# A change to a kernel

A Trainium2 kernel in raw Bass. Each change is traced through the code before it is run; then its result is given, and at the end why.

## The inputs

From the reference program:

~~~python
D_MODEL = 1024
BATCH = 1
SEQ = 2048
DEPTH = 1
CHUNK = 64
Q_BLOCK = 128
D_MIX = D_MODEL
D_ATTN = D_MIX // 2
D_RWKV = D_MIX - D_ATTN
DH_A = 64
DV_A = 2 * DH_A
H_A = D_ATTN // DV_A
ROT_DIM = DH_A // 4
ROPE_THETA = 500000.0
QK_NORM_EPS = 1e-6
SUBLN_EPS = 1e-5
RWKV_HEAD = 64
H_R = D_RWKV // RWKV_HEAD
DECAY_LORA = 64
AAA_LORA = 64
GATE_LORA = 128
LN_X_EPS = 64e-5
RWKV_COLS = 3 * D_RWKV + DECAY_LORA + AAA_LORA + GATE_LORA
D_IN = 3 * D_ATTN + RWKV_COLS
N_GROUPS = 4
EXPERTS_PER_GROUP = 8
N_EXPERTS = N_GROUPS * EXPERTS_PER_GROUP
TOP_K = 2
D_EXPERT = 512
MOE_BLOCK = 128
NORM_EPS = 1e-6
kernel_name = 'hymba_diffattn_rwkv7_hmoe_block'
_drawn_inputs = setup_inputs
def setup_inputs(seed: int = 0) -> dict:
    key = jax.random.key(seed)
    ks = iter(jax.random.split(key, 32))
    f32 = jnp.float32
    L = DEPTH
    nrm = lambda shape, sc: jax.random.normal(next(ks), shape, f32) * sc
    uni = lambda shape, lo, hi: jax.random.uniform(next(ks), shape, f32, lo, hi)
    return {
        'x': nrm((BATCH, SEQ, D_MODEL), 1.0),
        'ln1_g': 1.0 + nrm((L, D_MODEL), 0.02),
        'w_in': nrm((L, D_MODEL, D_IN), D_MODEL ** -0.5),
        'q_norm_g': 1.0 + nrm((L, DH_A), 0.02),
        'k_norm_g': 1.0 + nrm((L, DH_A), 0.02),
        'lambda_q1': nrm((L, DH_A), 0.1),
        'lambda_k1': nrm((L, DH_A), 0.1),
        'lambda_q2': nrm((L, DH_A), 0.1),
        'lambda_k2': nrm((L, DH_A), 0.1),
        'subln_g': 1.0 + nrm((L, DV_A), 0.02),
        'shift_mu': uni((L, RWKV_COLS), 0.0, 1.0),
        'w0': uni((L, D_RWKV), -6.5, -1.5),
        'w_lora_up': nrm((L, DECAY_LORA, D_RWKV), 0.1),
        'a0': nrm((L, D_RWKV), 0.1),
        'a_lora_up': nrm((L, AAA_LORA, D_RWKV), AAA_LORA ** -0.5),
        'g_lora_up': nrm((L, GATE_LORA, D_RWKV), GATE_LORA ** -0.5),
        'k_k': 0.85 + nrm((L, D_RWKV), 0.02),
        'k_a': 1.0 + nrm((L, D_RWKV), 0.02),
        'r_k': nrm((L, D_RWKV), 0.1),
        'ln_x_g': 1.0 + nrm((L, D_RWKV), 0.02),
        'ln_x_b': nrm((L, D_RWKV), 0.02),
        'w_out': nrm((L, D_MIX, D_MODEL), D_MIX ** -0.5),
        'ln2_g': 1.0 + nrm((L, D_MODEL), 0.02),
        'w_router_group': nrm((L, D_MODEL, N_GROUPS), D_MODEL ** -0.5),
        'b_router_group': nrm((L, N_GROUPS), 0.01),
        'w_router_expert': nrm((L, D_MODEL, N_EXPERTS), D_MODEL ** -0.5),
        'b_router_expert': nrm((L, N_EXPERTS), 0.01),
        'w_exp_gate': nrm((L, N_EXPERTS, D_MODEL, D_EXPERT), D_MODEL ** -0.5),
        'w_exp_up': nrm((L, N_EXPERTS, D_MODEL, D_EXPERT), D_MODEL ** -0.5),
        'w_exp_down': nrm((L, N_EXPERTS, D_EXPERT, D_MODEL), D_EXPERT ** -0.5),
    }
def setup_inputs(seed=0):
    import zlib
    import numpy as np
    out = dict(_drawn_inputs(seed))
    spreads = {}
    factors = {'k_norm_g': 8.992,
     'lambda_q1': 64.0,
     'w_lora_up': 2.739,
     'a0': 2.672,
     'k_k': 10.58,
     'k_a': 3.524,
     'ln_x_g': 9.498,
     'ln_x_b': 3.942,
     'b_router_group': 18.569,
     'b_router_expert': 13.527,
     'q_norm_g': 2.687,
     'lambda_k2': 3.045,
     'subln_g': 4.393,
     'ln2_g': 3.472}
    for name, (base, spread) in spreads.items():
        noise = np.random.default_rng([zlib.crc32(name.encode()), seed]).standard_normal(out[name].shape)
        drawn = base * np.exp(spread * noise) if base else spread * noise
        out[name] = __import__('jax').numpy.asarray(drawn.astype(out[name].dtype))
    for name, factor in factors.items():
        out[name] = (out[name] * factor).astype(out[name].dtype)
    return out
~~~

## The kernel

This version passes the check below. Parts that the changes do not touch are left out, as marked.

~~~python
from contextlib import ExitStack
import concourse.bass as bass
from concourse import mybir
import numpy as np
F32 = mybir.dt.float32
I32 = mybir.dt.int32
U32 = mybir.dt.uint32
ACT = mybir.ActivationFunctionType
ALU = mybir.AluOpType
AX = mybir.AxisListType.X
P = 128
D = 1024
S = 2048
KC = D // P
GT = 256
# ... lines 16 to 21 left out
NPAIR = 4
C = 64
# ... lines 24 to 31 left out
NB = 2 * S // BT + 2 * NE
# ... lines 33 to 43 left out
    def sb(self, name, shape, dt=F32):
        return self.ctx.enter_context(self.nc.sbuf_tensor(f"{self.tag}_{name}", shape, dt))
# ... lines 46 to 67 left out
for _p in range(NPAIR):
# ... lines 69 to 75 left out
for _p in range(NPAIR):
# ... lines 77 to 89 left out
def project(nc, io, dr, first_head):
    with ExitStack() as ctx:
# ... lines 92 to 96 left out
        ident = m.sb("ident", [P, P])
# ... lines 98 to 133 left out
        s_first = m.sem("first")
# ... lines 135 to 142 left out
        s_xs = m.sem("xs")
# ... lines 144 to 165 left out
        s_act = m.sem("act")
        s_dve = m.sem("dve")
# ... lines 168 to 183 left out
        def _(sp):
# ... lines 185 to 189 left out
            sp.dma_start(ident[:, :], io["c_ident"]).then_inc(s_first, 16)
# ... lines 191 to 242 left out
        def _(pe):
# ... lines 244 to 246 left out
            def transpose_x(g, t):
                pe.wait_ge(s_xs, XT * g + t + 1)
                pe.wait_ge(s_xnT, XT * g + t + 1)
                for k in range(KC):
                    ins = pe.transpose(tp[:, k, :], xt[:, t, k * P:(k + 1) * P], ident[:, :])
                ins.then_inc(s_tp, 1)
            def group(g, half):
                pe.wait_ge(s_xnT, XT * g + XT + 1)
                na = nd = 0
                for j, (kind, i) in enumerate(MAIN):
# ... lines 257 to 272 left out
                    for what, p in AUX_A[j]:
# ... lines 274 to 279 left out
                        elif what == "a":
                            pe.wait_ge(s_mixed, RT * g + 3)
                            lhs, rhs = loras[64:128, 0, cs], lo[64:128, 0, :]
                        elif what == "g":
                            pe.wait_ge(s_sig, g + 1)
                            lhs, rhs = loras[:, 1, cs], lot[:, 1, :]
                        elif what == "kk":
# ... lines 287 to 304 left out
        def _(act):
# ... lines 306 to 320 left out
            ch = Count(s_act, 0, XT)
# ... lines 322 to 326 left out
            with act.Fori(0, NG) as g:
                ch = Count(s_act, g + 1, XT)
                na = 0
                for j, (kind, i) in enumerate(MAIN):
# ... lines 331 to 334 left out
                    elif kind == "qk":
# ... lines 336 to 360 left out
                    for what, p in AUX_A[j]:
# ... lines 362 to 366 left out
                        elif what == "a":
                            ins = act.activation(za[:, 1, :], src, ACT.Tanh, bias=ncol[:, 4 + p:5 + p], scale=0.5)
                        elif what == "g":
                            act.wait_ge(o_g, 64 * g + 16 * p + 16)
                            ins = act.activation(gout[:, :], src, ACT.Copy)
                        elif what == "kk":
# ... lines 373 to 379 left out
        def _(dve):
# ... lines 381 to 398 left out
            def group(g, half):
                ch = Count(s_dve, g, 2 * RT - 14 + 4 * 7 + 8 * 3)
# ... lines 401 to 403 left out
                for j, (kind, i) in enumerate(MAIN):
# ... lines 405 to 428 left out
                    for what, p in AUX_A[j]:
                        ready = NA * g + ORDER_A.index((what, p)) + 3
                        if what == "kk":
# ... lines 432 to 442 left out
                            for x, left in enumerate((za[:, 1, :], kmod[:, :])):
                                at = 2 + (x if p < NPAIR // 2 else 1 - x)
# ... lines 445 to 508 left out
def attention_steps():
    steps = []
    for k in range(NU + LAG + 3):
# ... lines 512 to 526 left out
        if 0 <= k - LAG - 3 < NU:
            u = k - LAG - 3
            t, s = UNITS[u]
            steps += [("values", u)] + ([("out", t)] if u == last_unit(t) else [])
    return steps
def attend(nc, io, dr, keep):
    with ExitStack() as ctx:
# ... lines 534 to 537 left out
        ident = m.sb("ident", [P, P])
# ... lines 539 to 571 left out
        s_dve = m.sem("dve")
        block = ctx.enter_context(nc.Block())
        STEPS = attention_steps()
        def after(eng, sem, n):
# ... lines 576 to 578 left out
        def _(sp):
            def load(h):
                x = h % 2
                after(sp, s_sc, NU_H * (h - 1))
# ... lines 583 to 585 left out
                after(sp, s_pv, NU_H * (h - 1))
                sp.dma_start(vh[x][:, :, :], dr["v"][:, h * P:(h + 1) * P].rearrange("(t p) n -> p t n", p=P))\
                    .then_inc(s_ldv[x], 16)
            for dst, src in ((lams[:, :, :], io["lams"]), (mask[:, :, :], io["c_mask"]), (ident[:, :], io["c_ident"])):
# ... lines 590 to 594 left out
        def _(pe):
            pe.wait_ge(s_const, 48)
            for kind, u in STEPS:
                if kind == "scores":
# ... lines 599 to 602 left out
                    after(pe, s_exp, u - 1)
                    halves = [slice(64 * c, 64 * c + 64) for c in range(2)]
                    diag = s == i // 4
                    for c, rows in enumerate(halves):
                        ins = pe.matmul(sc[u % 2][:, c, 0:w], qT[h % 2][rows, i * P:(i + 1) * P],
                                        kT[h % 2][rows, s * SEG:s * SEG + w], start=True, stop=not diag)
                    if diag:
                        for c, rows in enumerate(halves):
                            ins = pe.matmul(sc[u % 2][:, c, w - C:w], mask[rows, 0, :], mask[rows, 1, C:],
                                            start=False, stop=True)
                    ins.then_inc(s_sc, 1)
                if kind == "turn":
                    pe.wait_ge(s_pd, u + 1)
                    after(pe, s_pt, u - 1)
                    for b in range(width(u) // P):
                        ins = pe.transpose(ptp[u % 2][:, b * P:(b + 1) * P],
                                           pd[:, u % 4, b * P:(b + 1) * P], ident[:, :])
                    ins.then_inc(s_tr, 1)
                if kind == "values":
# ... lines 622 to 626 left out
                    if s == 0:
                        after(pe, s_o, t - 1)
# ... lines 629 to 631 left out
                                        start=(n == 0), stop=(n == i))
                    ins.then_inc(s_pv, 1)
        @block.scalar
        def _(act):
            act.wait_ge(s_lam, 3)
            act.activation(lam[:, 2:4], lam[:, 0:2], ACT.Exp).then_inc(s_lam, 1)
            for kind, u in STEPS:
                if kind == "soft":
                    (t, s), w = UNITS[u], width(u)
                    act.wait_ge(s_mx, u + 1)
                    after(act, s_pd, u + 1 - RE)
                    for c in range(2):
                        ins = act.activation(e[:, u % RE, c, 0:w], sc[u % 2][:, c, 0:w], ACT.Exp,
                                             bias=nmx[:, t % RE, c, s:s + 1], accum_out=sums[:, t % RE, c, s:s + 1])
                    ins.then_inc(s_exp, 1)
                if kind == "maxima":
                    t = u
                    n = t % NT // 4 + 1
                    act.wait_ge(s_df, t + 1)
                    act.activation(f[:, t % RE, :, 0:n], f[:, t % RE, :, 0:n], ACT.Exp).then_inc(s_f, 1)
                if kind == "turn":
                    w = width(u)
                    act.wait_ge(s_tr, u + 1)
                    after(act, s_pv, u - 1)
                    act.activation(pt[:, u % 2, 0:w], ptp[u % 2][:, 0:w], ACT.Copy).then_inc(s_pt, 1)
        @block.gpsimd
        def _(pool):
            for kind, u in STEPS:
                if kind == "scale":
                    (t, s), w = UNITS[u], width(u)
                    pool.wait_ge(s_cf, t + 1)
                    after(pool, s_pd, u - 1)
                    pool.tensor_scalar(tt[:, u % 2, 0:w], e[:, u % RE, 1, 0:w], cf[:, t % RE, 1, s:s + 1], None,
                                       ALU.mult).then_inc(s_t, 1)
        @block.vector
        def _(dve):
            dve.wait_ge(s_const, 48)
            pairs = lams[:, :, :].rearrange("p (a b) n -> p a b n", b=2)
            dve.tensor_tensor(pairs[:, :, 0, :], pairs[:, :, 0, :], pairs[:, :, 1, :], ALU.mult).then_inc(s_lam, 2)
            dve.wait_ge(s_lam, 2)
            dve.tensor_reduce(lam[:, 0:2], pairs[:, :, 0, :], AX, ALU.add).then_inc(s_lam, 1)
            dve.wait_ge(s_lam, 4)
            dve.tensor_tensor(lam[:, 4:5], lam[:, 3:4], lam[:, 2:3], ALU.subtract).then_inc(s_lam, 1)
            dve.memset(sign[:, 0:1], 1.0)
            dve.wait_ge(s_lam, 5)
            dve.tensor_scalar(sign[:, 1:2], lam[:, 4:5], -LAMBDA_INIT, None, ALU.add).then_inc(s_sign, 1)
            dve.wait_ge(s_sign, 1)
            ch = Count(s_dve, 0, 5 * NT * H_A)
            for kind, u in STEPS:
                if kind == "soft":
                    (t, s), w = UNITS[u], width(u)
                    dve.wait_ge(s_sc, u + 1)
                    dve.tensor_reduce(nmx[:, t % RE, :, s], sc[u % 2][:, :, 0:w], AX, ALU.max, negate=True)\
                        .then_inc(s_mx, 1)
                if kind in ("maxima", "stats"):
                    t = u
                    n, r = t % NT // 4 + 1, t % RE
                    nm, den, rd, rs = (small[:, k, :] for k in range(4))
                if kind == "maxima":
                    dve.wait_ge(s_mx, last_unit(t) + 1)
                    link(dve, ch, dve.tensor_reduce(nm, nmx[:, r, :, 0:n], AX, ALU.min))
                    dve.tensor_tensor(f[:, r, :, 0:n], wide(nm, n), nmx[:, r, :, 0:n], ALU.subtract).then_inc(s_df, 1)
                if kind == "stats":
                    dve.wait_ge(s_f, t + 1)
                    link(dve, ch, dve.tensor_tensor(cf[:, r, :, 0:n], f[:, r, :, 0:n], sums[:, r, :, 0:n], ALU.mult))
                    link(dve, ch, dve.tensor_reduce(den, cf[:, r, :, 0:n], AX, ALU.add))
                    link(dve, ch, dve.reciprocal(rd, den))
                    link(dve, ch, dve.tensor_tensor(rs, rd, sign[:, :], ALU.mult))
                    dve.tensor_tensor(cf[:, r, :, 0:n], f[:, r, :, 0:n], wide(rs, n), ALU.mult).then_inc(s_cf, 1)
                    dve.wait_ge(s_cf, t + 1)
                if kind == "combine":
                    (t, s), w = UNITS[u], width(u)
                    dve.wait_ge(s_t, u + 1)
                    after(dve, s_tr, u - 3)
                    dve.scalar_tensor_tensor(pd[:, u % 4, 0:w], e[:, u % RE, 0, 0:w],
                                             cf[:, t % RE, 0, s:s + 1], tt[:, u % 2, 0:w], ALU.mult, ALU.add)\
                        .then_inc(s_pd, 1)
                if kind == "out":
                    t = u
                    dve.wait_ge(s_pv, last_unit(t) + 1)
# ... lines 712 to 723 stand in the diff
    return {key: n + 1 for n, key in enumerate(order)}
def recur(nc, io, dr, keep, ahead):
    with ExitStack() as ctx:
        m = Pool(nc, ctx, "rw")
        cin = [m.sb(f"cin{n}", [P, NPAIR, ROW]) for n in range(LOADS)]
        eye = m.sb("eye", [P, C])
        mgbk = m.sb("mgbk", [P, 2, 2 * C])
        mgl = m.sb("mgl", [P, 3, C])
        ident = m.sb("ident", [P, P])
# ... lines 733 to 739 stand in the diff
        state = [m.sb(f"state{n}", [P, NPAIR, C]) for n in range(2)]
        w4 = m.sb("w4", [P, NPAIR, 2, C])
        l8 = m.sb("l8", [P, NPAIR, C])
        q0, q1, q2, q3 = (m.sb(f"q{n}", [P, NPAIR, C]) for n in range(4))
        ty = [m.sb(f"ty{n}", [P, NPAIR, 2 * C]) for n in range(2)]
        sa0 = m.sb("sa0", [P, NPAIR, C])
        ds_ = m.sb("ds", [P, NPAIR, C])
        y = keep["y"]
        ps = [m.ps(f"ps{n}", [P, NPAIR, 4 * C]) for n in range(4)]
        s_const = m.sem("const")
        s_ld = [m.sem(f"ld{n}") for n in range(LOADS)]
        s_pe = m.sem("pe")
        s_act = m.sem("act")
        s_dve = m.sem("dve")
        s_init = m.sem("init")
        s_w0 = m.sem("w0_done")
        block = ctx.enter_context(nc.Block())
        on_pe, on_act, on_dve = counts(PE_TURN), counts(ACT_TURN), counts(DVE_TURN)
        HALVES = [slice(0, C), slice(C, P)]
        LO, HI, PAIR = slice(0, C), slice(C, 2 * C), slice(0, 2 * C)
        W0, PAIR2 = slice(2 * C, 3 * C), slice(2 * C, 4 * C)
        def live(c):
            return 0 <= c < NCH
        def first(p):
# ... lines 764 to 775 stand in the diff
            for dst, src in ((eye[:, :], io["c_eye"]), (mgbk[:, :, :], io["c_mgbk"]), (mgl[:, :, :], io["c_mgl"]),
                             (ident[:, :], io["c_ident"])):
                sp.dma_start(dst, src).then_inc(s_const, 16)
            for c in range(LOADS):
                sp.dma_start(cin[c][:, :, :], dr["chunks"][c]).then_inc(s_ld[c], 16)
            ahead(sp)
            for c in range(LOADS, NCH):
                sp.wait_ge(s_pe, on_pe["y1", c - LOADS])
                sp.wait_ge(s_dve, on_dve["st", c - LOADS])
                sp.dma_start(cin[c % LOADS][:, :, :], dr["chunks"][c]).then_inc(s_ld[c % LOADS], 16)
        @block.gpsimd
        def _(pool):
            for c in range(NCH):
                pool.wait_ge(s_dve, on_dve["gbk", c])
                for h in range(2):
                    rows = HALVES[h]
                    ins = pool.tensor_tensor(split(w2[c % 2][rows, :, W0]), g[c % RINGS["g"]][rows, :, 2 * h:2 * h + 2, LO],
                                             eye[rows, :].unsqueeze(1).unsqueeze(1).broadcast_to([C, 2, 2, C]), ALU.add)
                ins.then_inc(s_w0, 1)
        @block.tensor
        def _(pe):
            A, R, V = slice(0, C), slice(C, 2 * C), slice(4 * C, 5 * C)
# ... lines 798 to 808 stand in the diff
                return slice(2 * C, 3 * C) if p < 2 else slice(3 * C, 4 * C)
            def turn(k):
                S_, B_, A_, N_ = k, k + 1, k + 2, k + 3
                ba, bb, bc, bd = banks(k)
                xs, xa, xn = cin[S_ % LOADS], cin[A_ % LOADS], cin[N_ % LOADS]
                ga, gn, gs = (g[c % RINGS["g"]] for c in (A_, N_, S_))
                if live(S_):
# ... lines 816 to 860 stand in the diff
                    pe.wait_ge(s_w0, A_ + 1)
# ... lines 862 to 935 stand in the diff
            pe.wait_ge(s_const, 64)
            pe.wait_ge(s_init, 1)
            for k in range(-AHEAD, NCH):
                turn(k)
        @block.scalar
        def _(act):
            def copy(name, c, *pairs, after=None):
                act.wait_ge(s_pe, on_pe[after or name, c])
                for dst, src in pairs:
                    ins = act.activation(dst, src, ACT.Copy)
                ins.then_inc(s_act, 1)
            def turn(k):
                S_, B_, A_ = k, k + 1, k + 2
                ba, bb, bc, bd = banks(k)
# ... lines 950 to 973 stand in the diff
        def _(dve):
            def add(name, c, new, src, old):
                dve.wait_ge(s_pe, on_pe[name, c])
                dve.tensor_tensor(new[:, :, :], src, old[:, :, :], ALU.add).then_inc(s_dve, 1)
            def turn(k):
                S_, B_, A_, N_ = k, k + 1, k + 2, k + 3
                ba, bb, bc, bd = banks(k)
                if live(N_):
                    dve.wait_ge(s_pe, on_pe["gl", N_])
                    dve.tensor_tensor(gl[N_ % RINGS["gl"]][:, :, :, :], bb[:, :, LO].unsqueeze(2).broadcast_to([P, NPAIR, 3, C]),
                                      mgl[:, :, :].unsqueeze(1).broadcast_to([P, NPAIR, 3, C]), ALU.mult).then_inc(s_dve, 1)
                    dve.wait_ge(s_pe, on_pe["gbk", N_])
                    for r in range(2):
                        ins = dve.tensor_tensor(g[N_ % RINGS["g"]][:, r].rearrange("p (h q) n -> p h q n", h=2),
                                                whole(bd)[:, r].rearrange("p (h q) n -> p h q n", h=2),
                                                mgbk[:, :, :].unsqueeze(2).broadcast_to([P, 2, 2, 2 * C]), ALU.mult)
                    ins.then_inc(s_dve, 1)
                if live(S_):
                    low = HALVES[1]
                    dve.wait_ge(s_pe, on_pe["s2", S_])
                    dve.tensor_copy(sv[S_ % RINGS["sv"]][low, 2:4, :].rearrange("p q (r n) -> p r q n", r=2),
                                    split(ba[low, :, LO])).then_inc(s_dve, 1)
                if live(A_):
                    dve.wait_ge(s_pe, on_pe["r2", A_])
                    dve.tensor_tensor(q0[:, :, :], bd[:, :, HI], w2[A_ % 2][:, :, W0], ALU.add).then_inc(s_dve, 1)
# ... lines 999 to 1005 stand in the diff
                                      cin[S_ % LOADS][:, :, 5 * C:5 * C + 1].broadcast_to([P, NPAIR, C]), ALU.mult)\
                        .then_inc(s_dve, 1)
                if live(A_):
                    dve.wait_ge(s_dve, on_dve["r2", A_])
                    add("r3q", A_, q1, bd[:, :, LO], q0)
                    dve.wait_ge(s_dve, on_dve["r3q", A_])
                    add("r4", A_, q2, bd[:, :, LO], q1)
                if live(B_):
                    dve.wait_ge(s_dve, on_dve["r6", B_])
                    add("r8", B_, q5[B_ % 2], ba[:, :, LO], q3)
            dve.memset(state[0][:, :, :], 0.0).then_inc(s_init, 1)
            dve.wait_ge(s_const, 64)
            for k in range(-AHEAD, NCH):
                turn(k)
NEG = -1e30
class Early:
    def __init__(self, nc, io, dr, keep, ctx):
        m = Pool(nc, ctx, "me")
        self.dr, self.blank = dr, io["c_blank"]
        self.before = m.sb("before", [P, P])
        self.ones = m.sb("ones", [P, P])
        self.caps = m.sb("caps", [P, 2, NE])
        self.bnum = m.sb("bnum", [P, 2])
        self.w_out = keep["w_out"]
        self.w_rt = m.sb("w_rt", [P, KC, 4 + NE])
        self.b_rt = m.sb("b_rt", [P, 4 + NE])
        self.cols = keep["cols"]
        self.subln = m.sb("subln", [P, P])
        self.ident = keep["ident"]
        self.mean2 = m.sb("mean2", [P, P])
        self.giota = m.sb("giota", [P, NE])
        self.eiota = m.sb("eiota", [P, NE])
        self.bg = m.sb("bg", [P, 2, 2, NPAIR, GT])
        self.s_const, self.s_wout, self.s_blank = m.sem("const"), m.sem("wout"), m.sem("blank")
        self.s_bg = [m.sem(f"bg_ld{x}") for x in range(2)]
        self.consts = [(self.w_rt[:, :, :], io["w_rt"]),
                       (self.b_rt[:, :], io["b_rt"]), (self.cols[:, :], io["cols"]), (self.subln[:, :], io["subln"]),
                       (self.ident[:, :], io["c_ident"]), (self.mean2[:, :], io["c_mean2"]),
                       (self.giota[:, :], io["c_giota"]), (self.eiota[:, :], io["c_eiota"]),
                       (self.before[:, :], io["c_before"]), (self.ones[:, :], io["c_ones"]),
                       (self.caps[:, :, :], io["c_caps"]), (self.bnum[:, :], io["c_bnum"])]
        self.n_const = 16 * len(self.consts)
        self.w_v = io["w_out"][0].rearrange("(k p) n -> p k n", p=P)
    def load_bg(self, sp, T):
        for n, src in enumerate((self.dr["bonus"], self.dr["g"])):
            sp.dma_start(self.bg[:, T % 2, n], src[:, :, T * GT:(T + 1) * GT].rearrange("a p n -> p a n"))\
                .then_inc(self.s_bg[T % 2], 16)
    def ahead(self, sp):
        sp.dma_start(self.dr["table"].rearrange("(p n) w -> p (n w)", p=P), self.blank).then_inc(self.s_blank, 16)
        for dst, src in self.consts:
            sp.dma_start(dst, src).then_inc(self.s_const, 16)
        sp.dma_start(self.w_out[:, :, :], self.w_v).then_inc(self.s_wout, 16)
        for T in range(2):
            self.load_bg(sp, T)
class Weights:
    def __init__(self, nc, io, res, ctx):
        m = Pool(nc, ctx, "ew")
        self.io = io
        self.wgu = [res[:, c:c + 2 * KC * DE].rearrange("p (k a n) -> p k a n", k=KC, a=2) for c in (0, 2 * NT * DA)]
        self.wd = [res[:, 2 * KC * DE + x * 4 * D:2 * KC * DE + (x + 1) * 4 * D].rearrange("p (k n) -> p k n", n=D)
                   for x in range(2)]
        self.s_wi = [m.sem(f"wi{x}") for x in range(2)]
        self.s_wo = [m.sem(f"wo{x}") for x in range(2)]
    def gate_up(self, sp, e, x):
        for n, src in enumerate((self.io["w_exp_gate"], self.io["w_exp_up"])):
            sp.dma_start(self.wgu[x][:, :, n, :], src[0, e].rearrange("a (k p) n -> p (a k) n", p=P)).then_inc(self.s_wi[x], 16)
    def down(self, sp, e, x):
        sp.dma_start(self.wd[x], self.io["w_exp_down"][0, e].rearrange("a (k p) n -> p (a k) n", p=P)).then_inc(self.s_wo[x], 16)
def merge(nc, io, dr, keep, early, weights):
    with ExitStack() as ctx:
        m = Pool(nc, ctx, "mg")
        w_out, w_rt, b_rt, cols, subln, ident, mean2, giota, eiota, bg = (
            early.w_out, early.w_rt, early.b_rt, early.cols, early.subln, early.ident, early.mean2, early.giota,
            early.eiota, early.bg)
        s_const, s_wout, s_bg, N_CONST = early.s_const, early.s_wout, early.s_bg, early.n_const
        before, ones, caps, bnum = early.before, early.ones, early.caps, early.bnum
        y, o_all = keep["y"], keep["o"]
        rec, slot = keep["rec"], keep["slot"]
        eps = m.sb("eps", [P, 3])
        xin = m.sb("xin", [P, 2, XT, D])
# ... lines 1086 to 1089 left out
        mix = m.sb("mix", [P, 2, 2 * NPAIR, GT])
# ... lines 1091 to 1164 left out
        def _(sp):
# ... lines 1166 to 1168 left out
            def turn(i, x, prep, mean, main, late):
# ... lines 1170 to 1181 left out
                for t in range(XT):
                    rows = bass.ds(T * GT + t * P, P)
                    sp.wait_ge(s_h, 2 * T + t + 2)
                    sp.dma_start(io["out"][0, rows, :], hb[:, t, :]).then_inc(o_h[t], 16)
# ... lines 1186 to 1188 left out
                    sp.dma_start(dr["hn"][rows, :], hn[:, t, :]).then_inc(o_hn[t], 16)
# ... lines 1190 to 1217 left out
        def _(pe):
            def project_tile(i, x, t, between=None):
                T = 2 * i + x
                tok = slice(t * P, (t + 1) * P)
# ... lines 1222 to 1225 left out
                for n in range(2):
                    for k in range(KC):
# ... lines 1228 to 1231 left out
                        ins = pe.matmul(po[:, n, :], mix[:, x, k, tok], w_out[:, k, 512 * n:512 * n + 512],
                                        start=(k == 0), stop=(k == KC - 1))
                ins.then_inc(s_proj, 1)
            def transpose_h(tile, t):
                pe.wait_ge(s_hn, tile + 1)
                for k in range(KC):
                    ins = pe.transpose(ph[:, k, :], hn[:, t, k * P:(k + 1) * P], ident[:, :])
# ... lines 1239 to 1255 left out
            def transpose_o(i, x, t, first):
# ... lines 1257 to 1259 left out
                if not (first and t == 0):
                    pe.wait_ge(s_oTc, tile)
                for h in range(H_A):
                    ins = pe.transpose(pt[:, h * P:(h + 1) * P], tile_o(n, z, t)[:, h * P:(h + 1) * P], ident[:, :])
# ... lines 1264 to 1268 left out
            def turn(i, x, prep, mean, main, late):
# ... lines 1270 to 1285 left out
                elif late:
# ... lines 1287 to 1357 left out
        def _(dve):
# ... lines 1359 to 1440 left out
            def turn(i, x, prep, mean, main, late):
# ... lines 1442 to 1483 left out
                elif late:
# ... lines 1485 to 1492 left out
                if prep:
                    for p in range(NPAIR):
# ... lines 1495 to 1499 left out
                    dve.tensor_tensor(mix[:, z, NPAIR:, :], yf, bg[:, z, 1], ALU.mult).then_inc(s_mix, 1)
# ... lines 1501 to 1517 left out
def experts(nc, io, dr, keep, weights):
    with ExitStack() as ctx:
        m = Pool(nc, ctx, "ex")
        wgu, wd, s_wi, s_wo = weights.wgu, weights.wd, weights.s_wi, weights.s_wo
        ident, cols = keep["ident"], keep["cols"]
# ... lines 1523 to 1527 left out
        rows = m.sb("rows", [P, 2 * P], U32)
# ... lines 1529 to 1543 left out
        py = m.ps("py", [P, 512])
# ... lines 1545 to 1570 left out
        def blocks_of(eng, v):
            n = eng.value_load(keep["blocks"][0:1, 0, bass.ds(v, 1)], min_val=2, max_val=S // BT + 1)
            first = eng.value_load(keep["blocks"][0:1, 1, bass.ds(v, 1)], min_val=0, max_val=NB - 2)
            return n, first
        def below(b, top):
            return nc.s_assert_within(b, 0, top, skip_runtime_bounds_check_because="the experts' blocks add up to at most NB")
        @block.sync
        def _(sp):
            def refill(i, q):
                n, first = blocks_of(sp, 4 * i + q - 2)
                sp.wait_ge(s_pgu, first + n)
                weights.gate_up(sp, bass.ds(EPG * q + i, 1), q % 2)
                sp.wait_ge(s_py, first + n)
# ... lines 1584 to 1593 left out
        def _(pool):
# ... lines 1595 to 1597 left out
            def next_x(b):
                pool.wait_ge(s_x, 16 * b + 16)
                pool.sem_inc(s_apart, 1)
                pool.tensor_copy(idx[:, :], rows[:, bass.ds(b + 2, 1)]).then_inc(s_idx, 1)
# ... lines 1602 to 1606 left out
            def rows_acc(b, x):
                pool.tensor_copy(ida[:, :], rows[:, bass.ds(b, 1)]).then_inc(s_ida, 1)
# ... lines 1609 to 1612 left out
            def scatter(b, x):
                pool.wait_ge(o_y, 16 * b + 32)
                pool.sem_inc(s_apart, 1)
                pool.tensor_copy(idy[:, :], rows[:, bass.ds(b, 1)]).then_inc(s_idy, 1)
# ... lines 1617 to 1626 left out
            for b, (to, sem) in enumerate(((xf, s_xf), (xb, s_x))):
                pool.indirect_dma_start(to[:, :], None, hn2, bass.IndirectOffsetOnAxis(rows[:, b:b + 1], 0),
# ... lines 1629 to 1650 left out
        def _(pe):
            def transpose_x(x=xb):
                for k in range(4):
                    ins = pe.transpose(px[:, k, :], x[:, k * P:(k + 1) * P], ident[:, :])
# ... lines 1655 to 1662 left out
            def transpose_h(b):
                pe.wait_ge(s_hh, b + 1)
                pe.wait_ge(s_hT, b + 1)
                for part in range(2):
                    ins = pe.transpose(phT[:, part * P:(part + 1) * P], hh[:, part * P:(part + 1) * P], ident[:, :])
# ... lines 1668 to 1686 left out
            def rest(i, x, n, first):
                with pe.Fori(0, n - 1) as j:
                    body(below(first + j + 1, NB - 1), x, below(first + j, NB - 1), i, x)
            def turn(i, x, n, first):
                pe.wait_ge(s_wi[1 - x], 32 * (i + x) + 32)
                pe.sem_inc(s_apart_pe, 1)
                body(below(first + n, NB - 1), 1 - x, below(first + n - 1, NB - 1), i, x)
            for n in range(2):
                pe.wait_ge(s_te, n + 1)
                pe.transpose(ptab[:, n, 0, 0:P], te[:, n].rearrange("p h t -> p (h t)"), ident[:, :]).then_inc(s_pte, 1)
                pe.wait_ge(s_tg, n + 1)
                pe.transpose(ptab[:, n, 1, 0:P], tg[:, n].rearrange("p h t -> p (h t)"), ident[:, :]).then_inc(s_ptg, 1)
# ... lines 1699 to 1705 left out
            with pe.Fori(0, NE // 2 - 1) as i:
                for x in range(2):
                    n, first = blocks_of(pe, 2 * i + x)
                    rest(i, x, n, first)
                    turn(i, x, n, first)
            i = NE // 2 - 1
            n, first = blocks_of(pe, 2 * i)
            rest(i, 0, n, first)
            turn(i, 0, n, first)
            n, first = blocks_of(pe, 2 * i + 1)
            rest(i, 1, n, first)
            last = below(first + n - 1, NB - 1)
# ... lines 1718 to 1745 left out
        def _(dve):
# ... lines 1747 to 1756 left out
            def add(b, x, turn):
                dve.wait_ge(s_py, b + 1)
                dve.wait_ge(s_acc[x], 16 * turn + 16)
                dve.wait_ge(o_y, 16 * b + 16)
                dve.scalar_tensor_tensor(yb[x][:, :], py[:, :], gates[:, bass.ds(b, 1)], acc[x][:, :],
                                         ALU.mult, ALU.add).then_inc(s_yb, 1)
# ... lines 1763 to 1772 left out
            for n in range(2):
                dve.wait_ge(s_pte, n + 1)
                dve.tensor_copy(rows[:, n * P:(n + 1) * P], ptab[:, n, 0, 0:P]).then_inc(s_rows, 1)
# ... lines 1776 to 1787 left out
def build(nc, io, out):
    def scratch(name, shape, dt=F32):
        return nc.dram_tensor(name, shape, dt).ap()
    dr = {
        "qk": scratch("qk_s", [8, P, S]), "v": scratch("v_s", [S, DA]),
        "chunks": scratch("chunks_s", [NCH, P, NPAIR, ROW]),
        "hn": scratch("hn_s", [S, D]), "table": scratch("table_s", [TABLE, 2]), "spare": scratch("spare_s", [2, P, 1]),
        "bonus": scratch("bonus_s", [NPAIR, P, S]), "g": scratch("g_s", [NPAIR, P, S]),
    }
    io["out"] = out
    with ExitStack() as ctx:
# ... lines 1799 to 1808 left out
        keep["ident"], keep["cols"] = m.sb("ident", [P, P]), m.sb("cols", [P, PC_N])
# ... lines 1810 to 1822 left out
def constants():
# ... lines 1824 to 1833 left out
    ones2 = np.kron(np.eye(2), np.ones((64, 64))).astype(np.float32)
# ... lines 1835 to 1847 left out
    return {"c_ident": np.eye(P, dtype=np.float32), "c_ones2": ones2, "c_cosin": cosin,
# ... lines 1849 to 1872 left out
    both = np.concatenate([np.asarray(inputs["w_router_group"])[0], np.asarray(inputs["w_router_expert"])[0]], 1)
    arrays["w_rt"] = np.ascontiguousarray(both.reshape(KC, P, 4 + NE).transpose(1, 0, 2))
    both = np.concatenate([np.asarray(inputs["b_router_group"])[0], np.asarray(inputs["b_router_expert"])[0]])
# ... lines 1876 to 1887 left out
~~~

## The check

Each version is built for the chip and then run in the instruction-level simulator with its race detector on. The run must end, and the outputs must be finite and agree with the reference within bounds. A version can fail by a data race, a semaphore race, a deadlock, NaN or inf, wrong values, a read of memory that it has not written, or a refusal by the build. The simulator fills memory that was never written with NaN and refuses most reads of bytes that still belong to an earlier tile.

## Change 1, to the kernel above

~~~diff
--- before.py
+++ after.py
@@ -712,12 +712,12 @@
                     h, i = t // NT, t % NT
                     dve.tensor_copy(keep["o"][:, i, h * P:(h + 1) * P], op[t % 2][:, 0:P]).then_inc(s_o, 1)
             ch.end("attend, VectorE")
-PE_TURN = (("s1", 0), ("gl", 3), ("r1", 2), ("gbk", 3), ("s2", 0), ("r5", 1), ("r2", 2), ("s3", 0), ("r6", 1), ("tok", 2),
+PE_TURN = (("s1", 0), ("gl", 3), ("r5", 1), ("gbk", 3), ("bk", 2), ("r1", 2), ("s2", 0), ("r2", 2), ("s3", 0), ("v", 2), ("r6", 1),
            ("r3q", 2), ("r3l", 2), ("r7", 1), ("y1", 0), ("r4", 2), ("y2", 0), ("r8", 1), ("s0", 1))
-ACT_TURN = (("s1", 0), ("r1", 2), ("sa", 0), ("r5", 1), ("r2", 2), ("tok", 2), ("r3l", 2), ("r7", 1), ("y", 0))
+ACT_TURN = (("s1", 0), ("r5", 1), ("bk", 2), ("r1", 2), ("sa", 0), ("r2", 2), ("v", 2), ("r3l", 2), ("r7", 1), ("y", 0))
 DVE_TURN = (("gl", 3), ("gbk", 3), ("sa", 0), ("r2", 2), ("s3", 0), ("r6", 1), ("st", 0), ("r3q", 2), ("r4", 2), ("r8", 1))
 AHEAD = 3
-RINGS = {"gl": 3, "g": 4, "tbk": 2, "sv": 3}
+RINGS = {"gl": 3, "g": 4, "tbk": 3, "sv": 3}
 LOADS = 5
 def counts(turn):
     order = [(name, k + ahead) for k in range(-AHEAD, NCH) for name, ahead in turn if 0 <= k + ahead < NCH]
@@ -733,7 +733,7 @@
         gl = [m.sb(f"gl{n}", [P, NPAIR, 3, C]) for n in range(RINGS["gl"])]
         old = keep["first_head"].rearrange("p a s -> p (a s)").rearrange("p (n r q c) -> p n r q c", n=4, r=2, q=NPAIR)
         g = [old[:, n] for n in range(RINGS["g"])]
-        tbk = [m.sb(f"tbk{n}", [P, NPAIR, 2 * C]) for n in range(RINGS["tbk"])]
+        tbk = [m.sb(f"tbk{n}", [P, 2, NPAIR, C]) for n in range(RINGS["tbk"])]
         sv = [m.sb(f"sv{n}", [P, NPAIR, 2 * C]) for n in range(RINGS["sv"])]
         w2 = [m.sb(f"w2{n}", [P, NPAIR, 3 * C]) for n in range(2)]
         q5 = [m.sb(f"q5{n}", [P, NPAIR, C]) for n in range(2)]
@@ -764,12 +764,16 @@
             return p % 2 == 0
         def whole(couple):
             return couple.rearrange("p a n -> p (a n)").rearrange("p (r q n) -> p r q n", r=2, q=NPAIR)
+        def keys(couple):
+            return couple.rearrange("p (r a) n -> p r (a n)", r=2)[:, :, 0:NPAIR * C]
+        def values(couple, rows):
+            return couple[rows, 1::2, 0:2 * C]
         def split(ap):
             return ap.rearrange("p (r q) n -> p r q n", r=2)
         def banks(k):
             a, b, c, d = 0, 1, 2, 3
             for _ in range(k + AHEAD):
-                a, b, c, d = d, a, c, b
+                a, b, c, d = d, a, b, c
             return ps[a], ps[b], ps[c], ps[d]
         @block.sync
         def _(sp):
@@ -798,11 +802,12 @@
             AR, BK = slice(0, 2 * C), slice(2 * C, 4 * C)
             def product(out, lhs, rhs, start=True, stop=True):
                 return pe.matmul(out, lhs, rhs, start=start, stop=stop)
-            def heads():
-                for q in range(2):
-                    for p in (q, q + 2):
-                        for r in range(2):
-                            yield p, r, HALVES[r], HALVES[p // 2], HALVES[1 - p // 2], 2 * r + p % 2
+            def head(p, r):
+                return p, r, HALVES[r], HALVES[p // 2], HALVES[1 - p // 2], 2 * r + p % 2
+            def by_features():
+                return [head(q + 2 * h, r) for q in range(2) for h in range(2) for r in range(2)]
+            def by_tokens():
+                return [head(q + 2 * h, r) for q in range(2) for r in range(2) for h in range(2)]
             def features(r):
                 return slice(r * C, (r + 1) * C)
             def b_of(p):
@@ -816,45 +821,55 @@
                     if S_ > 0:
                         pe.wait_ge(s_dve, on_dve["st", S_ - 1])
                     pe.wait_ge(s_pe, on_pe["s0", S_])
-                    for p, r, f, t, u, j in heads():
+                    for p, r, f, t, u, j in by_features():
                         ins = product(ba[t, j, LO], xs[f, p, A], state[S_ % 2][f, p, :], False, not first(p))
                     ins.then_inc(s_pe, 1)
                 if live(N_):
                     pe.wait_ge(s_ld[N_ % LOADS], 16 * (N_ // LOADS) + 16)
                     if live(k):
                         pe.wait_ge(s_dve, on_dve["r8", k])
-                    for p, r, f, t, u, j in heads():
+                    for p, r, f, t, u, j in by_features():
                         ins = product(bb[t, j, LO], xn[f, p, A], xn[f, p, b_of(p)])
                     ins.then_inc(s_pe, 1)
-                if live(A_):
-                    pe.wait_ge(s_dve, on_dve["gbk", A_])
+                if live(B_):
+                    pe.wait_ge(s_dve, on_dve["r4", B_])
                     if live(k - 1):
                         pe.wait_ge(s_act, on_act["y", k - 1])
                     elif live(k + 1):
-                        pe.wait_ge(s_act, on_act["tok", k + 1])
-                    l = gl[A_ % RINGS["gl"]]
-                    for p, r, f, t, u, j in heads():
-                        product(bc[t, j, HI], l[t, j, 0, :], ga[t, r, p, LO])
-                        ins = product(bc[t, j, LO], ga[t, r, p, LO], l[t, j, 0, :])
+                        pe.wait_ge(s_act, on_act["v", k + 1])
+                    l = gl[B_ % RINGS["gl"]]
+                    for p, r, f, t, u, j in by_features():
+                        product(bc[f, p, LO], q2[t, j, :], eye[t, :])
+                        ins = product(bc[f, p, HI], l[t, j, 1, :], q2[t, j, :])
                     ins.then_inc(s_pe, 1)
                 if live(N_):
-                    for p, r, f, t, u, j in heads():
+                    for p, r, f, t, u, j in by_features():
                         ins = product(whole(bd)[:, r, p, :], xn[f, p, BK], xn[f, p, AR])
+                    ins.then_inc(s_pe, 1)
+                if live(A_):
+                    if live(N_):
+                        pe.wait_ge(s_dve, on_dve["gl", N_])
+                    for p, r, f, t, u, j in by_features():
+                        ins = product(keys(bb)[:, r, p * C:(p + 1) * C], xa[f, p, BK], eye[f, :])
+                    ins.then_inc(s_pe, 1)
+                    pe.wait_ge(s_dve, on_dve["gbk", A_])
+                    if live(B_):
+                        pe.wait_ge(s_act, on_act["r5", B_])
+                    l = gl[A_ % RINGS["gl"]]
+                    for q in range(2):
+                        for r in range(2):
+                            for h in range(2):
+                                p, r, f, t, u, j = head(q + 2 * h, r)
+                                product(bc[t, j, HI], l[t, j, 0, :], ga[t, r, p, LO])
+                            for h in range(2):
+                                p, r, f, t, u, j = head(q + 2 * h, r)
+                                ins = product(bc[t, j, LO], ga[t, r, p, LO], l[t, j, 0, :])
                     ins.then_inc(s_pe, 1)
                 if live(S_):
                     pe.wait_ge(s_dve, on_dve["r8", S_])
                     pe.wait_ge(s_act, on_act["s1", S_])
-                    for p, r, f, t, u, j in heads():
+                    for p, r, f, t, u, j in by_tokens():
                         ins = product(ba[t, j, LO], q5[S_ % 2][t, j, :], sa0[t, j, :])
-                    ins.then_inc(s_pe, 1)
-                if live(B_):
-                    pe.wait_ge(s_dve, on_dve["r4", B_])
-                    if live(N_):
-                        pe.wait_ge(s_dve, on_dve["gl", N_])
-                    l = gl[B_ % RINGS["gl"]]
-                    for p, r, f, t, u, j in heads():
-                        product(bb[f, p, LO], q2[t, j, :], eye[t, :])
-                        ins = product(bb[f, p, HI], l[t, j, 1, :], q2[t, j, :])
                     ins.then_inc(s_pe, 1)
                 if live(A_):
                     pe.wait_ge(s_act, on_act["r1", A_])
@@ -862,74 +877,79 @@
                     if live(N_):
                         pe.wait_ge(s_dve, on_dve["gbk", N_])
                     w = w2[A_ % 2]
-                    for p, r, f, t, u, j in heads():
-                        product(bd[t, j, 0:2 * C], w[t, j, 0:C], w[t, j, C:3 * C])
-                        ins = product(bd[t, j, 2 * C:3 * C], w[t, j, C:2 * C], w[t, j, 0:C])
+                    for q in range(2):
+                        for r in range(2):
+                            for h in range(2):
+                                p, r, f, t, u, j = head(q + 2 * h, r)
+                                product(bd[t, j, 0:2 * C], w[t, j, 0:C], w[t, j, C:3 * C])
+                            for h in range(2):
+                                p, r, f, t, u, j = head(q + 2 * h, r)
+                                ins = product(bd[t, j, 2 * C:3 * C], w[t, j, C:2 * C], w[t, j, 0:C])
                     ins.then_inc(s_pe, 1)
                 if live(S_):
                     pe.wait_ge(s_act, on_act["sa", S_])
                     pe.wait_ge(s_dve, on_dve["sa", S_])
-                    for p, r, f, t, u, j in heads():
-                        ins = product(ba[f, p, LO], tbk[S_ % RINGS["tbk"]][:, p, features(r)], sv[S_ % RINGS["sv"]][:, p, features(r)])
+                    for p, r, f, t, u, j in by_features():
+                        ins = product(ba[f, p, LO], tbk[S_ % RINGS["tbk"]][:, r, p, :], sv[S_ % RINGS["sv"]][:, p, features(r)])
+                    ins.then_inc(s_pe, 1)
+                if live(A_):
+                    for p in (0, 2, 1, 3):
+                        u = HALVES[1 - p // 2]
+                        ins = product(values(bb, u)[:, p % 2, :], xa[:, p, V], ident[:, :])
                     ins.then_inc(s_pe, 1)
                 if live(B_):
                     pe.wait_ge(s_act, on_act["r5", B_])
-                    for p, r, f, t, u, j in heads():
-                        ins = product(bb[t, j, LO], ty[0][f, p, LO], ty[0][f, p, HI])
+                    if live(A_):
+                        pe.wait_ge(s_act, on_act["r1", A_])
+                    for p, r, f, t, u, j in by_features():
+                        ins = product(bc[t, j, LO], ty[0][f, p, LO], ty[0][f, p, HI])
                     ins.then_inc(s_pe, 1)
                 if live(A_):
-                    for p in (0, 2, 1, 3):
-                        product(bc[HALVES[1 - p // 2], p, PAIR2], xa[:, p, V], ident[:, :])
-                    for p in range(NPAIR):
-                        ins = product(bc[:, p, PAIR], xa[:, p, BK], ident[:, :])
-                    ins.then_inc(s_pe, 1)
                     pe.wait_ge(s_dve, on_dve["r2", A_])
                     pe.wait_ge(s_act, on_act["r2", A_])
-                    for p, r, f, t, u, j in heads():
+                    for p, r, f, t, u, j in by_tokens():
                         ins = product(bd[t, j, LO], w4[t, j, 1, :], q0[t, j, :])
                     ins.then_inc(s_pe, 1)
                     if live(S_):
                         pe.wait_ge(s_dve, on_dve["s3", S_])
-                    for p, r, f, t, u, j in heads():
+                    for p, r, f, t, u, j in by_tokens():
                         ins = product(ba[t, j, LO], w4[t, j, 0, :], w4[t, j, 1, :])
                     ins.then_inc(s_pe, 1)
                 if live(B_):
                     pe.wait_ge(s_dve, on_dve["r6", B_])
                     l = gl[B_ % RINGS["gl"]]
-                    for p, r, f, t, u, j in heads():
-                        product(bb[f, p, LO], q3[t, j, :], eye[t, :])
-                        ins = product(bb[f, p, HI], l[t, j, 2, :], q3[t, j, :])
+                    for p, r, f, t, u, j in by_features():
+                        product(bc[f, p, LO], q3[t, j, :], eye[t, :])
+                        ins = product(bc[f, p, HI], l[t, j, 2, :], q3[t, j, :])
                     ins.then_inc(s_pe, 1)
                 if live(S_):
                     if live(A_):
-                        pe.wait_ge(s_act, on_act["tok", A_])
-                    elif live(k - 1):
-                        pe.wait_ge(s_act, on_act["y", k - 1])
-                    for p, r, f, t, u, j in heads():
-                        ins = product(bc[f, p, LO], state[S_ % 2][f, p, :], xs[f, p, R], first(p), False)
+                        pe.wait_ge(s_act, on_act["v", A_])
+                    for p, r, f, t, u, j in by_features():
+                        ins = product(bb[f, p, LO], state[S_ % 2][f, p, :], xs[f, p, R], first(p), False)
                     ins.then_inc(s_pe, 1)
                 if live(A_):
                     pe.wait_ge(s_dve, on_dve["r3q", A_])
                     pe.wait_ge(s_act, on_act["r3l", A_])
-                    for p, r, f, t, u, j in heads():
+                    for p, r, f, t, u, j in by_tokens():
                         ins = product(bd[t, j, LO], l8[t, j, :], q1[t, j, :])
                     ins.then_inc(s_pe, 1)
                 if live(S_):
                     pe.wait_ge(s_pe, on_pe["y1", S_])
-                    for p, r, f, t, u, j in heads():
-                        ins = product(bc[f, p, LO], sv[S_ % RINGS["sv"]][:, p, features(r)], gs[:, r, p, HI], False, not first(p))
+                    for p, r, f, t, u, j in by_features():
+                        ins = product(bb[f, p, LO], sv[S_ % RINGS["sv"]][:, p, features(r)], gs[:, r, p, HI], False, not first(p))
                     ins.then_inc(s_pe, 1)
                 if live(B_):
                     pe.wait_ge(s_act, on_act["r7", B_])
                     if not live(A_) and live(S_):
                         pe.wait_ge(s_dve, on_dve["s3", S_])
-                    for p, r, f, t, u, j in heads():
+                    for p, r, f, t, u, j in by_features():
                         ins = product(ba[t, j, LO], ty[1][f, p, LO], ty[1][f, p, HI])
                     ins.then_inc(s_pe, 1)
-                    pe.wait_ge(s_act, on_act["tok", B_])
+                    pe.wait_ge(s_act, on_act["v", B_])
                     if live(A_):
                         pe.wait_ge(s_dve, on_dve["r4", A_])
-                    for p, r, f, t, u, j in heads():
+                    for p, r, f, t, u, j in by_tokens():
                         ins = product(bd[t, j, LO], g[B_ % RINGS["g"]][u, r, p, LO], sv[B_ % RINGS["sv"]][u, p, features(r)],
                                       first(p), False)
                     ins.then_inc(s_pe, 1)
@@ -950,24 +970,24 @@
                 top, low = HALVES
                 if live(S_):
                     copy("s1", S_, (sa0[:, :, :], ba[:, :, LO]))
+                if live(B_):
+                    copy("r5", B_, (ty[0][:, :, :], bc[:, :, PAIR]))
                 if live(A_):
+                    copy("bk", A_, (tbk[A_ % RINGS["tbk"]].rearrange("p r a n -> p r (a n)"), keys(bb)))
                     copy("r1", A_, (w2[A_ % 2][:, :, PAIR], bc[:, :, PAIR]))
                 if live(S_):
                     copy("sa", S_, (sv[S_ % RINGS["sv"]][top, 0:2, :].rearrange("p q (r n) -> p r q n", r=2),
                                     split(ba[top, :, LO])), after="s2")
-                if live(B_):
-                    copy("r5", B_, (ty[0][:, :, :], bb[:, :, PAIR]))
                 if live(A_):
                     act.wait_ge(s_dve, on_dve["r2", A_])
                     copy("r2", A_, (w4[:, :, :, :], bd.rearrange("p a (x y n) -> p a x y n", x=2, y=2)[:, :, :, 0, :]))
                     v = sv[A_ % RINGS["sv"]]
-                    copy("tok", A_, (v[low, 0:2, :], bc[low, 0:2, PAIR2]), (v[top, 2:4, :], bc[top, 2:4, PAIR2]),
-                         (tbk[A_ % RINGS["tbk"]][:, :, :], bc[:, :, PAIR]))
+                    copy("v", A_, (v[low, 0:2, :], values(bb, low)), (v[top, 2:4, :], values(bb, top)))
                     copy("r3l", A_, (l8[:, :, :], ba[:, :, LO]))
                 if live(B_):
-                    copy("r7", B_, (ty[1][:, :, :], bb[:, :, PAIR]))
+                    copy("r7", B_, (ty[1][:, :, :], bc[:, :, PAIR]))
                 if live(S_):
-                    copy("y", S_, (y[:, :, S_ * C:(S_ + 1) * C], bc[:, :, LO]), after="y2")
+                    copy("y", S_, (y[:, :, S_ * C:(S_ + 1) * C], bb[:, :, LO]), after="y2")
             for k in range(-AHEAD, NCH):
                 turn(k)
         @block.vector
@@ -999,7 +1019,7 @@
                 if live(S_):
                     add("s3", S_, ds_, ba[:, :, LO], state[S_ % 2])
                 if live(B_):
-                    add("r6", B_, q3, bb[:, :, LO], q2)
+                    add("r6", B_, q3, bc[:, :, LO], q2)
                 if live(S_):
                     dve.wait_ge(s_dve, on_dve["s3", S_])
                     dve.tensor_tensor(state[1 - S_ % 2][:, :, :], ds_[:, :, :],
~~~

### Trace

1. The diff, hunk by hunk.
 - PE_TURN, ACT_TURN: "tok" splits into "bk" and "v"; "r5" moves ahead of "gbk" on TensorE and ahead of "bk" on ScalarE. RINGS["tbk"] goes from 2 to 3.
 - tbk becomes [P, 2, NPAIR, C]; 2 KiB per partition in each slot, one slot more.
 - New views `keys` and `values`; the `banks` rotation becomes (d, a, b, c).
 - `heads` becomes `by_features` and `by_tokens`.
 - TensorE: r5 and r7 move to bc; keys and values go to bb; y goes to bb.
 - ScalarE copies and VectorE r6 follow those couples.

2. Rotation. Each ps is [P, 4, 256] fp32, 4 KiB, two banks; four make all eight. Old step: a,b,c,d = d,a,c,b. New step: a(k+1)=d(k), b(k+1)=a(k), c(k+1)=b(k), d(k+1)=c(k).
 - Chunk roles: the r8 sum for B_ is made in bd by s0 and in ba by r7. At k+1 that chunk is S_, and s1 accumulates on ba(k+1)=bd(k). s0 leaves `first(p), False` in bd; s1 adds with `False, not first(p)`. This agrees.
 - r8 reads ba(k)[LO], which becomes bb(k+1); gl at k+1 writes bb and waits on DVE "r8" of chunk k+1, if live(k). In turn k, B_=k+1, so the needed wait is r8 of chunk k+1. At turn k+1 the code reads `on_dve["r8", k]` with k the new turn, which is that chunk. It closes.

3. TensorE emission order against PE_TURN: s1, gl, r5, gbk, bk, r1, s2, r2, s3, v, r6, r3q, r3l, r7, y1, r4, y2, r8, s0. The code emits: S s1; N gl; B r5; N gbk; A bk, r1; S s2; A r2; S s3; A v; B r6; A r3q, r3l; B r7; S y1; A r4; S y2; B r8, s0. The lists agree one for one.
 ScalarE: s1, r5, bk, r1, sa, r2, v, r3l, r7, y, equal to ACT_TURN. DVE_TURN is unchanged: gl, gbk, sa, r2, s3, r6, st, r3q, r4, r8.

4. Can r5 overwrite bc before its old readers finish? bc(k)=bb(k-1). Readers of bb(k-1): y of chunk k-1, v, bk, gl. The r5 wait is `on_act["y", k - 1]`, later than v and bk on ScalarE. DVE gl(k-1) precedes r4, which r5 waits for: `on_dve["r4", B_]` is of turn k-1. When k-1 is not live but k+1 is, the wait is `on_act["v", k + 1]`, whose chunk is A_ of turn k-1. For k=0: y of -1 absent, v of 1 waited. For k=-1: B_=0, v of chunk 0, at turn -2. Closed.

5. r1 in bc: the PAIR half was read by the r5 copy; r1 waits `on_act["r5", B_]` if B_ is live. At k=-2, B_=-1 is dead; bc(-2)=bb(-3), read at -3 by DVE gl (N_=0). r1 waits on gbk of A_=0, a later DVE entry. At k=NCH-2, A_ is dead, so r1 does not run.
 r5's next product in bc (named r6) writes [t, j, LO] after `on_act["r5", B_]` and `on_act["r1", A_]`. r7's operands: q3 after DVE r6, which read bc LO. r7 writes bc HI, last read by the r1 copy, already waited. At k=NCH-2 r1 is dead and r5 was waited.

6. Bank conflicts in bc: ACT reads whole bc (both banks) at r5, while TensorE continues with gbk on bd, bk on bb. r1 waits for r5. During the r1 copy TensorE does s2 on ba, r2 on bd, s3 on ba, v on bb. Then r6 waits r1. DVE reads bc for r6; TensorE proceeds to r3q on bd, r3l on ba; r7 waits DVE r6. During the ACT r7 copy of bc, TensorE does y1 on bb, r4 on bd, y2, then r8 on ba. DVE reads none of bc then. Next turn bc(k) becomes bd(k+1): gbk writes it. What orders it after the r7 copy? TensorE waited `on_act["r7", B_]` before r8. Good.

7. Couple bb. gl writes [t, j, LO], DVE gl reads it. Keys: `couple.rearrange("p (r a) n -> p r (a n)", r=2)[:, :, 0:256]`, so r picks a in 0..1, flattened to 512, first 256: row a=2r, all 256 columns. gl's LO columns at a=2r are overwritten, after `on_dve["gl", N_]`. Values: a=1 and 3, columns 0:128. The v matmul writes rows u, a=1+2*(p%2), columns 0:128, from ident N=128. gl's a=1,3 LO was read already.
 If N_ is dead (k=NCH-3 on), does bk follow any reader of bb(k)=ba(k-1)? DVE r8 of turn k-1 (chunk k) reads ba(k-1)[LO]. With N_ live, gl waited `on_dve["r8", k]`. With N_ dead, gl is skipped. At k=NCH-3, A_=NCH-1 is live and N_=NCH is dead. bk writes bb with no wait on DVE r8 of chunk k in its own branch.

8. What earlier waits in turn NCH-3 cover DVE r8 of chunk k? s1 waits st S_-1 (turn k-1, before r8) and s0 on s_pe. r5 waits `on_dve["r4", B_]`, B_=k+1, which is the r4 of turn k-1: DVE order has r4 then r8, so r8 is one later. r5's ACT wait is y of k-1. `on_dve["gbk", A_]` was at turn k-1 and comes after bk anyway. `on_dve["r8", S_]` is waited only before s2, after bk and r1. Does the ACT y of k-1 imply r8? No: y waits y2 on s_pe. Thus nothing before bk in this turn waits for DVE r8 of chunk NCH-3.

9. Does the passing code have a wait here? Its first write to bb with N_ dead was the r5 block after s2, following `on_dve["r8", S_]`; so that placement was covered there, while the new bk is earlier. Could an indirect chain exist through ScalarE? The s1 copy of turn k waits only on PE. Its r5 copy waits PE r5. Neither depends on DVE r8.

10. Overlap. DVE r8 reads `ba[:, :, LO]` of turn k-1: every a, columns 0:64, both banks. bk writes a=0 and 2, columns 0:256, of the same couple. DVE r8 follows `s_pe >= r8` plus `on_dve["r6", B_]`; r8 needs TensorE's r8 product, then TensorE itself issues s0, s1 (eight products and one wait), r5 (16 products, after y). r5 waits on ScalarE's y copy, which waits y2, issued before r8. In practice DVE r8 takes one small tensor_tensor and probably ends first, but nothing orders it. A race detector going by semaphore order would see TensorE's write and VectorE's read as unordered.

11. Does s0 or a later matmul in turn k-1 wait for something after DVE r8? s0 at turn k-1 (chunk k) has waits v B_ and r4 A_; `on_dve["r4", A_]` is r4 of chunk k+1, at turn k-1, immediately before r8. The remaining `pe.wait_ge(s_pe, on_pe["s0", S_])` is TensorE only. So the gap stands for k=NCH-3, a single turn. For k=NCH-2 onward, bk is off; y1 writes bb after `on_dve["r8", S_]`.

12. Remaining places. tbk ring 3: bk of A_ writes slot A_%3, whose former reader s3 was chunk A_-3, turn k-1's S_; ScalarE's y of k-1 waited y2, later than s3. With ring 3 it closes. sv is written by "v" after PE v; former reader y2 of chunk A_-3 is covered too. r8 in g uses sv after `on_act["v", B_]`. Its bd target was read by DVE r4, waited. The v write meets ScalarE's bk copy of bb: r2 waits `on_act["r1", A_]`, later than bk. y1 waits v. Next turn's ba(k+1)=bd(k), cc(k+1)=bb(k): step 4 covers them.

13. Forecast. Every steady-state turn looks ordered; the tail turn k=NCH-3 has bk writing the couple that DVE r8 of chunk k still reads, with its only guard, `on_dve["r8", k]`, inside `if live(N_)`. Shapes, counts and values otherwise agree. An unordered PSUM write against a read is the expected first failure, since the detector judges ordering and not elapsed time.

Verdict before the run: it fails with a data race (chance of passing: 14 in 100).

### Result

The version failed with a data race.

~~~text
PsumBankConflict: PSUM bank conflict (core 0): PE WRITE(rw_ps1) and the earlier DVE READ(rw_ps1) both use PSUM bank 2, partitions 0-31, and nothing orders them: the earlier instruction is DVE instruction #2568 and engine PE is only synchronized with DVE instructions through #2567.
Prior Instruction I-16995 : DVE TensorTensor wait:S[rw_pe]>=575 out=[dt.float32@rw_q51_set:[[256, 128], [1, 256]]] in=[dt.float32@rw_ps1_set:[[1024, 128], [256, 4], [1, 64]], dt.float32@rw_q3_set:[[256, 128], [1, 256]]] op=AluOpType.add  update:S[rw_dve]++1
Current Instruction I-15236 :  PE Matmult out=[dt.float32@rw_ps1_set:[[1024, 128], [1, 64]]] in=[dt.float32@rw_eye_set:[[64, 64], [1, 64]], dt.float32@rw_cin1_set+128:[[1284, 64], [1, 128]]] start_tensor_calc=True stop_tensor_calc=True tile_size=(64, 128) tile_position=(0, 0) 
~~~

## Trying a fix

Steps 7 to 11 found this: in turn `NCH-3`, `bk` writes `rw_ps1`, reading `rw_cin1` (chunk 31), while VectorE's `r8` of chunk 29, `rw_pe` at least 575, fills `rw_q51`. TensorE is ordered only through #2567, the `r4`; #2568 needs its own wait once `gl` is dead.

~~~diff
--- before.py
+++ after.py
@@ -850,4 +850,6 @@
                     if live(N_):
                         pe.wait_ge(s_dve, on_dve["gl", N_])
+                    elif live(k):
+                        pe.wait_ge(s_dve, on_dve["r8", k])
                     for p, r, f, t, u, j in by_features():
                         ins = product(keys(bb)[:, r, p * C:(p + 1) * C], xa[f, p, BK], eye[f, :])
~~~

The new wait orders `bk` after VectorE's last read of that couple in the one turn where `gl` no longer does. It needs only the previous turn's `r8` product, already issued by TensorE, so it closes no deadlock cycle. No increment or ring changes. The remaining turns, including the ends of the loop, look ordered when recounted; the risk is a later fault in the new layout that the early stop hid. Chance of passing: 88 in 100.

The patched version passed the check.

The run confirms that the added wait orders `bk` after the read and builds no deadlock; the patched version was not run on a chip. It cures the fault, and nothing of the change is undone. It gives up only the overlap of `bk` with that read in turn `NCH-3`, where `live(k)` is true. No other printed place shows the same slip.

## Why change 1 failed

The deciding rule is the one in the Trainium skill's page "PSUM — Partial Sum Buffer": a TensorE write and a VectorE read on one bank and quadrant at the same time collide, with an error and mostly wrong reads. Before the change, the first write to bb in that turn was r5, after the wait on `on_dve["r8", S_]`. A chip is harmed whenever the two overlap; no chip run shows how often.

The trace in hindsight. Steps 7 to 11 reach the real cause, and step 9 rightly names what protected the old code.

False: step 6, "During the r1 copy TensorE does s2 on ba, r2 on bd, s3 on ba, v on bb". TensorE waits on `on_act["r1", A_]` before r2, so of these only s2 can overlap the copy. False: step 10, s1 with "eight products and one wait". For S_ > 0 it has two waits, "st" and "s0". False: step 6, that r8 on ba runs during the r7 copy. TensorE waits on `on_act["r7", B_]` before r8, as the same step later says. False: step 2, "The r8 sum for B_ is made in bd by s0 and in ba by r7". The product in ba is r8 itself, r7 writes bc, and s0 in bd starts the sum that s1 continues. Step 12 also calls s0 r8: the product that reads g and sv into bd is s0. Its closing words, that step 4 covers both new places, go too far: step 4 covers only bc(k+1)=bb(k), while for ba(k+1)=bd(k) the wait on `on_dve["r4", A_]` before s0 orders the write after VectorE's last read. None of these touches the cause.

The patched version's pass settles the remaining orderings for the simulator.

To carry over. When a new early write joins a software pipeline over rotating PSUM couples, check the tail turns, where the stage whose `if live(...)` block held the guarding wait has ended and the new writer still runs.
